# Tap split, product slots and join buffer of the depthwise convolution, and the placement of one weight split at the end of the residual loop

A Trainium2 kernel in raw Bass, reviewed for correctness before it was run.

## The reference

~~~python
import jax, jax.numpy as jnp
from jax import lax
import numpy as np
D_MODEL = 2048
BATCH = 1
SEQ = 256
DEPTH = 2
DEC_BATCH = 8
DEC_SEQ = 8
PAST_LEN = 2048
PAGE_SIZE = 128
N_A_LAYERS = DEPTH // 2
N_B_LAYERS = DEPTH - N_A_LAYERS
CONV_A_WIDTH = 31
FFN_CONV_WIDTH = 3
D_FF = ((8 * D_MODEL // 3 + 255) // 256) * 256
HEAD_DIM = 64
N_HEADS = D_MODEL // HEAD_DIM
N_KV_HEADS = max(1, N_HEADS // 8)
GROUP = N_HEADS // N_KV_HEADS
WINDOW = 128
BLOCK = WINDOW
DN_ALPHA = (2.0 * DEPTH) ** 0.25
DN_BETA = (8.0 * DEPTH) ** -0.25
LN_EPS = 1e-5
NEG_BIG = -1e30
kernel_name = 'yoco_conformer_swa_sink_decoder_step'
def layer_norm(x, g, b):
    xf = x.astype(jnp.float32)
    mu = jnp.mean(xf, axis=-1, keepdims=True)
    var = jnp.mean(jnp.square(xf - mu), axis=-1, keepdims=True)
    y = (xf - mu) * lax.rsqrt(var + LN_EPS) * g.astype(jnp.float32) + b.astype(jnp.float32)
    return y.astype(x.dtype)
def causal_dwconv(u, prev, w, bias):
    ext = jnp.concatenate([prev.astype(u.dtype), u], axis=1)
    y = lax.conv_general_dilated(ext, w[:, None, :].astype(u.dtype), window_strides=(1,), padding='VALID',
                                 dimension_numbers=('NWC', 'WIO', 'NWC'), feature_group_count=u.shape[-1])
    return y + bias, ext[:, -(w.shape[0] - 1):]
def conformer_conv(x, prev, w_in, b_in, w_dw, b_dw, g_n, b_n, w_out, b_out):
    a, gate = jnp.split(x @ w_in + b_in, 2, axis=-1)
    u = a * jax.nn.sigmoid(gate)
    u, new_prev = causal_dwconv(u, prev, w_dw, b_dw)
    u = jax.nn.silu(layer_norm(u, g_n, b_n))
    return u @ w_out + b_out, new_prev
def conv_ffn(x, prev, w_up, w_dw, b_dw, w_down):
    g, v = jnp.split(x @ w_up, 2, axis=-1)
    g, new_prev = causal_dwconv(g, prev, w_dw, b_dw)
    return (jax.nn.gelu(g, approximate=False) * v) @ w_down, new_prev
def alibi_slopes():
    return 2.0 ** (-8.0 * jnp.arange(1, N_HEADS + 1, dtype=jnp.float32) / N_HEADS)
def _band(a, nb):
    a = a.reshape((a.shape[0], nb + 1, BLOCK) + a.shape[2:])
    return jnp.concatenate([a[:, :-1], a[:, 1:]], axis=2)
def sink_window_attention(q, k_ext, v_ext, key_valid, sinks):
    n, t = q.shape[:2]
    if t % BLOCK == 0:
        nb, qb = t // BLOCK, BLOCK
        kb, vb = _band(k_ext, nb), _band(v_ext, nb)
        valid = _band(key_valid[None], nb)[0]
    else:
        nb, qb = 1, t
        kb, vb = k_ext[:, None], v_ext[:, None]
        valid = key_valid[None]
    qg = q.reshape(n, nb, qb, N_KV_HEADS, GROUP, HEAD_DIM)
    s = jnp.einsum('nbqkgd,nbskd->nbkgqs', qg, kb, preferred_element_type=jnp.float32) * (HEAD_DIM ** -0.5)
    dist = WINDOW + jnp.arange(qb)[:, None] - jnp.arange(kb.shape[2])[None, :]
    slopes = alibi_slopes().reshape(N_KV_HEADS, GROUP)[:, :, None, None]
    s = s - slopes * dist.astype(jnp.float32)
    mask = ((dist >= 0) & (dist <= WINDOW))[None] & valid[:, None, :]
    s = jnp.where(mask[:, None, None], s, NEG_BIG)
    sink = sinks.astype(jnp.float32).reshape(N_KV_HEADS, GROUP)[:, :, None, None]
    m = jnp.maximum(jnp.max(s, axis=-1, keepdims=True), sink)
    p = jnp.exp(s - m)
    p = (p / (jnp.sum(p, axis=-1, keepdims=True) + jnp.exp(sink - m))).astype(v_ext.dtype)
    o = jnp.einsum('nbkgqs,nbskd->nbqkgd', p, vb)
    return o.reshape(n, t, N_HEADS * HEAD_DIM)
def trunk(x, conv_a_prev, ffn_prev, k_prev, v_prev, prev_valid, params):
    (a_w_in, a_b_in, a_w_dw, a_b_dw, a_norm_g, a_norm_b, a_w_out, a_b_out, w_kv, b_w_q, b_sinks, b_w_o,
     f_w_up, f_w_dw, f_b_dw, f_w_down, ln_mix_g, ln_mix_b, ln_ffn_g, ln_ffn_b) = params
    n, t = x.shape[:2]
    new_conv_a, new_ffn = [], []
    k_ext = v_ext = key_valid = None
    for l in range(DEPTH):
        if l < N_A_LAYERS:
            mix, st = conformer_conv(x, conv_a_prev[l], a_w_in[l], a_b_in[l], a_w_dw[l], a_b_dw[l],
                                     a_norm_g[l], a_norm_b[l], a_w_out[l], a_b_out[l])
            new_conv_a.append(st)
        else:
            j = l - N_A_LAYERS
            q = (x @ b_w_q[j]).reshape(n, t, N_HEADS, HEAD_DIM)
            mix = sink_window_attention(q, k_ext, v_ext, key_valid, b_sinks[j]) @ b_w_o[j]
        x = layer_norm(DN_ALPHA * x + mix, ln_mix_g[l], ln_mix_b[l])
        f, st = conv_ffn(x, ffn_prev[l], f_w_up[l], f_w_dw[l], f_b_dw[l], f_w_down[l])
        new_ffn.append(st)
        x = layer_norm(DN_ALPHA * x + f, ln_ffn_g[l], ln_ffn_b[l])
        if l == N_A_LAYERS - 1:
            kv = (x @ w_kv).reshape(n, t, 2, N_KV_HEADS, HEAD_DIM)
            k_ext = jnp.concatenate([k_prev.astype(x.dtype), kv[:, :, 0]], axis=1)
            v_ext = jnp.concatenate([v_prev.astype(x.dtype), kv[:, :, 1]], axis=1)
            key_valid = jnp.concatenate([jnp.full((WINDOW,), prev_valid), jnp.ones((t,), dtype=bool)])
    return x, jnp.stack(new_conv_a), jnp.stack(new_ffn), k_ext[:, -WINDOW:], v_ext[:, -WINDOW:]
def setup_inputs(seed: int = 0) -> dict:
    key = jax.random.key(seed)
    ks = jax.random.split(key, 32)
    nrm = lambda k, shape, scale: jax.random.normal(k, shape, dtype=jnp.float32) * scale
    D, F, KVW = D_MODEL, D_FF, N_KV_HEADS * HEAD_DIM
    return {
        'x_prompt': nrm(ks[0], (BATCH, SEQ, D), 1.0),
        'x_sample': nrm(ks[1], (DEC_BATCH, DEC_SEQ, D), 1.0),
        'state_conv_a': nrm(ks[2], (N_A_LAYERS, DEC_BATCH, CONV_A_WIDTH - 1, D), 0.5),
        'state_ffn_conv': nrm(ks[3], (DEPTH, DEC_BATCH, FFN_CONV_WIDTH - 1, F), 1.0),
        'cache_k_win': nrm(ks[4], (DEC_BATCH, WINDOW, N_KV_HEADS, HEAD_DIM), 1.0),
        'cache_v_win': nrm(ks[5], (DEC_BATCH, WINDOW, N_KV_HEADS, HEAD_DIM), 1.0),
        'a_w_in': nrm(ks[6], (N_A_LAYERS, D, 2 * D), D ** -0.5),
        'a_b_in': nrm(ks[7], (N_A_LAYERS, 2 * D), 0.02),
        'a_w_dw': nrm(ks[8], (N_A_LAYERS, CONV_A_WIDTH, D), CONV_A_WIDTH ** -0.5),
        'a_b_dw': nrm(ks[9], (N_A_LAYERS, D), 0.02),
        'a_norm_g': 1.0 + nrm(ks[10], (N_A_LAYERS, D), 0.02),
        'a_norm_b': nrm(ks[11], (N_A_LAYERS, D), 0.02),
        'a_w_out': nrm(ks[12], (N_A_LAYERS, D, D), D ** -0.5 * DN_BETA),
        'a_b_out': nrm(ks[13], (N_A_LAYERS, D), 0.02),
        'w_kv': nrm(ks[14], (D, 2 * KVW), D ** -0.5),
        'b_w_q': nrm(ks[15], (N_B_LAYERS, D, N_HEADS * HEAD_DIM), D ** -0.5),
        'b_sinks': nrm(ks[16], (N_B_LAYERS, N_HEADS), 0.5),
        'b_w_o': nrm(ks[17], (N_B_LAYERS, N_HEADS * HEAD_DIM, D), (N_HEADS * HEAD_DIM) ** -0.5 * DN_BETA),
        'f_w_up': nrm(ks[18], (DEPTH, D, 2 * F), D ** -0.5),
        'f_w_dw': nrm(ks[19], (DEPTH, FFN_CONV_WIDTH, F), FFN_CONV_WIDTH ** -0.5),
        'f_b_dw': nrm(ks[20], (DEPTH, F), 0.02),
        'f_w_down': nrm(ks[21], (DEPTH, F, D), F ** -0.5 * DN_BETA),
        'ln_mix_g': 1.0 + nrm(ks[22], (DEPTH, D), 0.02),
        'ln_mix_b': nrm(ks[23], (DEPTH, D), 0.02),
        'ln_ffn_g': 1.0 + nrm(ks[24], (DEPTH, D), 0.02),
        'ln_ffn_b': nrm(ks[25], (DEPTH, D), 0.02),
    }
def reference(x_prompt, x_sample, state_conv_a, state_ffn_conv, cache_k_win, cache_v_win,
              a_w_in, a_b_in, a_w_dw, a_b_dw, a_norm_g, a_norm_b, a_w_out, a_b_out,
              w_kv, b_w_q, b_sinks, b_w_o, f_w_up, f_w_dw, f_b_dw, f_w_down,
              ln_mix_g, ln_mix_b, ln_ffn_g, ln_ffn_b):
    params = (a_w_in, a_b_in, a_w_dw, a_b_dw, a_norm_g, a_norm_b, a_w_out, a_b_out, w_kv, b_w_q, b_sinks, b_w_o,
              f_w_up, f_w_dw, f_b_dw, f_w_down, ln_mix_g, ln_mix_b, ln_ffn_g, ln_ffn_b)
    bp, dt = x_prompt.shape[0], x_prompt.dtype
    zero_conv_a = jnp.zeros((N_A_LAYERS, bp, CONV_A_WIDTH - 1, D_MODEL), dt)
    zero_ffn = jnp.zeros((DEPTH, bp, FFN_CONV_WIDTH - 1, D_FF), dt)
    zero_kv = jnp.zeros((bp, WINDOW, N_KV_HEADS, HEAD_DIM), dt)
    y_prompt, conv_a_prompt, ffn_conv_prompt, k_win_prompt, v_win_prompt = trunk(
        x_prompt, zero_conv_a, zero_ffn, zero_kv, zero_kv, False, params)
    y_sample, conv_a_sample, ffn_conv_sample, k_win_sample, v_win_sample = trunk(
        x_sample, state_conv_a, state_ffn_conv, cache_k_win, cache_v_win, True, params)
    return (y_prompt, y_sample, conv_a_prompt, ffn_conv_prompt, k_win_prompt, v_win_prompt,
            conv_a_sample, ffn_conv_sample, k_win_sample, v_win_sample)
_drawn_inputs = setup_inputs
def setup_inputs(seed=0):
    import zlib
    import numpy as np
    out = dict(_drawn_inputs(seed))
    spreads = {}
    factors = {'a_b_dw': 5.772,
     'a_norm_g': 8.0,
     'a_norm_b': 8.0,
     'a_b_out': 3.623,
     'b_sinks': 4.59,
     'f_b_dw': 8.0}
    for name, (base, spread) in spreads.items():
        noise = np.random.default_rng([zlib.crc32(name.encode()), seed]).standard_normal(out[name].shape)
        drawn = base * np.exp(spread * noise) if base else spread * noise
        out[name] = __import__('jax').numpy.asarray(drawn.astype(out[name].dtype))
    for name, factor in factors.items():
        out[name] = (out[name] * factor).astype(out[name].dtype)
    return out
~~~

## The kernel before

This version passed the check below.

Parts that the change does not touch are left out, as marked.

~~~python
from contextlib import ExitStack, nullcontext
from collections import namedtuple
import numpy as np
import concourse.bass as bass
from concourse import mybir
F32 = mybir.dt.float32
F32R = mybir.dt.float32r
ALU = mybir.AluOpType
ACT = mybir.ActivationFunctionType
AXX = mybir.AxisListType.X
P = 128
D = 2048
KD = D // P
SEQ = 256
NB, NQ = 8, 8
NS = NB * NQ
T = SEQ + NS
DFF = 5632
KF = DFF // P
HALF = KF // 2
LAYERS = 2
CW = 31
HIST = CW - 1
FW = 3
SEG = 8
NSEG = T // SEG
PSEG = SEQ // SEG
SEGW = HIST + SEG
HD = 64
NH = 32
WINDOW = 128
SKEYS = WINDOW + NQ
ALPHA = float((2.0 * LAYERS) ** 0.25)
EPS = 1e-5
QSCALE = float(HD ** -0.5)
BATCHES = [(0, 1), (1, 2), (2, 4), (4, 8), (8, 12), (12, 16)]
NBT = len(BATCHES)
VECTOR_CENTERS = 3
POOL_TAPS = 14
PROD_SLOTS = 12
DVE_TAPS = CW - POOL_TAPS
MASKED = 1e35
Phase = namedtuple("Phase", "name base groups kt")
def phases():
    out, base = {}, 0
    order = [("w_in", 2 * KD, 8), ("w_out", KD, 8)]
    for l in range(LAYERS):
        if l == 1:
            order += [("w_kv", 4, 8), ("w_q", KD, 8), ("w_o", KD, 8)]
        for h in range(2):
            order += [(f"up{l}{h}", 2 * HALF, 8), (f"down{l}{h}", KD, HALF // 2)]
    for name, groups, kt in order:
        out[name] = Phase(name, base, groups, kt)
        base += groups
    return out
PARAMS = [("b_in", (2 * KD, 1)), ("w_dw", (KD, CW)), ("b_dw", (KD, 1)), ("norm_g", (KD, 1)), ("norm_b", (KD, 1)),
          ("b_out", (KD, 1)), ("f_w_dw", (LAYERS * KF, FW)), ("f_b_dw", (LAYERS * KF, 1)),
          ("mix_g", (LAYERS * KD, 1)), ("mix_b", (LAYERS * KD, 1)), ("ffn_g", (LAYERS * KD, 1)),
          ("ffn_b", (LAYERS * KD, 1)), ("sinks", (NH, 1)), ("sinks_s", (2, 1))]
CONSTS = [("ident", (P,)), ("ones_mean", (P,)), ("ones_tile", (P,)), ("dist", (3, P)), ("dist_s", (SKEYS,)),
# ... lines 61 to 68 left out
def trunk_kernel(nc, io):
# ... lines 70 to 72 left out
    with ExitStack() as ctx:
        def sb(name, shape, dt=F32):
            return ctx.enter_context(nc.sbuf_tensor(name, shape, dt))
        def sem(name):
            return ctx.enter_context(nc.semaphore(name))
        def bank(name):
            return ctx.enter_context(nc.psum_tensor(name, [P, 512], F32))
        xr = sb("xr", [P, KD, T])
        xh = sb("xh", [P, KD, T], F32R)
        xl = sb("xl", [P, KD, T], F32R)
        CHUNK = HALF // 2 * P
        w_raw = sb("w_raw", [P, 4, CHUNK])
        w_hi = sb("w_hi", [P, 4, CHUNK], F32R)
        w_lo = sb("w_lo", [P, 4, CHUNK], F32R)
        params = sb("params", [P, n_params])
        consts = sb("consts", [P, n_consts])
        work = sb("work", [P, 2, T])
        rows4 = sb("rows4", [P, 4, T])
        acc_sum, acc_sq, shift, rstd = (rows4[:, i, :] for i in range(4))
        probs_t = rows4[:, :, :].rearrange("p a b -> p (a b)")[:, 0:6 * P]
        ffn_in = sb("ffn_in", [P, KF, NB, FW - 1])
        ffn_out = sb("ffn_out", [P, KF, NB + 1, FW - 1])
        gate_s = sb("gate_s", [P, NB, FW - 1 + NQ])
        with nc.sbuf_tensor("conv_y", [P, KD, T], F32) as conv_y, \
                nc.sbuf_tensor("u_pad", [P, HIST + T], F32) as u_pad, \
                nc.sbuf_tensor("u_seg", [P, NSEG, SEGW], F32) as u_seg, \
                nc.sbuf_tensor("hist", [P, KD, NB, HIST], F32) as hist, \
                nc.sbuf_tensor("prods", [P, PROD_SLOTS, T], F32) as prods, \
                nc.sbuf_tensor("taps_pool", [P, T], F32) as taps_pool, \
                nc.sbuf_tensor("taps_part", [P, T], F32) as taps_part:
            pass
        with nc.sbuf_tensor("k_t", [P, 2, T], F32) as k_t, \
                nc.sbuf_tensor("kc_t", [P, 2, NB, WINDOW], F32) as kc_t, \
                nc.sbuf_tensor("v_c", [P, NB, 4 * HD], F32) as v_c, \
                nc.sbuf_tensor("v_p", [P, 2, 4 * HD], F32) as v_p, \
                nc.sbuf_tensor("v_n", [P, NB, 4 * HD], F32) as v_n, \
                nc.sbuf_tensor("qo", [P, KD, T], F32) as qo, \
                nc.sbuf_tensor("q_st", [P, 2, SEQ], F32) as q_st, \
                nc.sbuf_tensor("q_s", [P, 2, NB, 8, NQ], F32) as q_s, \
                nc.sbuf_tensor("probs", [P, 2, 3, P], F32) as probs, \
                nc.sbuf_tensor("smx", [P, 6, 6], F32) as smx:
            pass
        hh = sb("hh", [P, HALF, T], F32R)
        hl = sb("hl", [P, HALF, T], F32R)
        acc = [bank("acc0"), bank("acc1")]
        sc = [bank("sc0"), bank("sc1")]
        pt = [bank("pt0"), bank("pt1")]
        ot = bank("ot")
        st = bank("st")
# ... lines 122 to 124 left out
        def const(name):
            a, n, shape = ccols[name]
            v = consts[:, a:a + n]
            return v.rearrange("p (i t) -> p i t", t=shape[1]) if len(shape) == 2 else v
        ident, ones_mean, ones_tile = const("ident"), const("ones_mean"), const("ones_tile")
        v_t = work[:, :, :]
        probs_s = [v[:, 0:4 * SKEYS].rearrange("p (u k) -> p u k", u=4) for v in (
# ... lines 132 to 144 left out
        hist_loaded, state_saved, useg_built = sem("hist_loaded"), sem("state_saved"), sem("useg_built")
        prod_ready, parts_joined = sem("prod_ready"), sem("parts_joined")
        products_summed, sum_taken = sem("products_summed"), sem("sum_taken")
        dve_taps, pool_taps, conv0_done = sem("dve_taps"), sem("pool_taps"), sem("conv0_done")
# ... lines 149 to 184 left out
        def _(sp):
            def load(p, ip, par_, wait=True, chunks=(0, 1)):
                for j in chunks:
                    slot, n = 2 * par_ + j, p.kt * P
                    if wait:
                        sp.wait_ge(lo_ready, splits(p, ip - 1, par_, j) if p.base == 0 and isinstance(ip, int)
                                   else chunk(p, ip, par_, j) - 3)
                    sp.dma_start(w_raw[:, slot, 0:n], io[p.name][2 * ip + par_, :, j * n:(j + 1) * n]
                                 ).then_inc(raw_loaded[slot], 16)
# ... lines 194 to 210 left out
                    sp.dma_start(params[:, :], io["params"]).then_inc(tables_loaded, 16)
                    sp.dma_start(consts[:, :], io["consts"]).then_inc(tables_loaded, 16)
                    sp.dma_start(hist[:, 0, :, :], io["conv_state"][:, 0]).then_inc(hist_loaded, 16)
                    load(p, 1, 1)
                    sp.dma_start(hist[:, 1:KD, :, :], io["conv_state"][:, 1:KD]).then_inc(hist_loaded, 16)
                with sp.Fori(first, p.groups // 2) as ip:
                    load(p, ip, 0)
                    load(p, ip, 1)
            for lo, hi in BATCHES[2:]:
                lo = 0 if lo == 2 else lo
                sp.wait_ge(applied, 4 * KD + hi)
                sp.dma_start(io["y"][:, lo:hi, :], xr[:, lo:hi, :]).then_inc(y_saved, 16)
            sp.wait_ge(y_saved, 16 * (NBT - 2))
        @block.gpsimd
        def _(pool):
            def conv_taps(i, first=False):
                if not first:
                    pool.wait_ge(shift_taken, 1)
                    pool.wait_ge(parts_joined, i)
                for n in range(POOL_TAPS):
                    pool.wait_ge(prod_ready, POOL_TAPS * i + n + 1)
                    if n:
                        pool.wait_ge(pool_taps, POOL_TAPS * i + n)
                    pool.tensor_tensor(taps_pool[:, :], prods[:, n % PROD_SLOTS, :], taps_pool[:, :] if n else shift, ALU.add
                                       ).then_inc(pool_taps, 1)
            pool.wait_ge(zero_ready, 2)
            conv_taps(0, first=True)
            pool.dma_start(ffn_in[:, :, :, :], io["ffn_state"][0]).then_inc(ffn_in_loaded, 16)
            pool.dma_start(io["kc_out"], io["k_cache"][:, NQ:WINDOW, :]).then_inc(kv_saved, 16)
            pool.dma_start(io["vc_out"], io["v_cache"][:, NQ:WINDOW, :]).then_inc(kv_saved, 16)
            with pool.Fori(1, KD - 1) as i:
                conv_taps(i)
            def center(n, src):
                pool.wait_ge(mean_taken, n + 1)
                for lo, hi in BATCHES[VECTOR_CENTERS:]:
                    pool.tensor_tensor(src[:, lo:hi, :], src[:, lo:hi, :], over_tiles(shift, hi - lo), ALU.subtract
                                       ).then_inc(pool_centered, 1)
            center(0, conv_y)
            center(1, xr)
            pool.wait_ge(h_ready, KF)
            pool.dma_start(io["ffn_state_out"][0], ffn_out[:, :, :, :]).then_inc(ffn_out_saved, 16)
            pool.dma_start(ffn_in[:, :, :, :], io["ffn_state"][1]).then_inc(ffn_in_loaded, 16)
            center(2, xr)
            pool.wait_ge(multiplied, 2 * ph["w_kv"].base)
            pool.dma_start(kc_t[:, :, :, :], io["k_cache_t"]).then_inc(cache_loaded, 16)
            pool.dma_start(v_c[:, :, :], io["v_cache"].rearrange("n k c -> k n c")).then_inc(cache_loaded, 16)
            pool.wait_ge(bank_read[0], bank_count(ph["w_kv"], 1))
            pool.wait_ge(bank_read[1], bank_count(ph["w_kv"], 1))
            pool.dma_start(io["k_new"], k_t[:, :, :]).then_inc(kv_saved, 16)
            pool.dma_start(io["v_new"], v_t).then_inc(kv_saved, 16)
            center(3, xr)
            pool.wait_ge(h_ready, 2 * KF)
            pool.dma_start(io["ffn_state_out"][1], ffn_out[:, :, :, :]).then_inc(ffn_out_saved, 16)
            center(4, xr)
            pool.wait_ge(state_saved, 16 * KD)
            pool.wait_ge(kv_saved, 64)
            pool.wait_ge(ffn_out_saved, 32)
        @block.tensor
        def _(pe):
            def project_chunk(p, ip, par_, j, hi, lo, rhs_wait=None):
                slot = 2 * par_ + j
                if j == 0 and not (p.base == 0 and isinstance(ip, int) and ip == 0):
                    pe.wait_ge(bank_read[par_], bank_count(p, ip) - 1)
                pe.wait_ge(lo_ready, splits(p, ip, par_, j))
                for i in range(p.kt):
                    k = j * p.kt + i
                    if rhs_wait is not None:
                        pe.wait_ge(rhs_wait[0], rhs_wait[1] + k + 1)
                    wh, wl = w_hi[:, slot, i * P:(i + 1) * P], w_lo[:, slot, i * P:(i + 1) * P]
# ... lines 280 to 345 left out
            def add_moments(i, between=None):
                first, last = isinstance(i, int) and i == 0, isinstance(i, int) and i == KD - 1
                pe.wait_ge(shifted, i + 1)
                mm = pe.matmul(st[:, 0:T], ones_mean, conv_y[:, i, :], start=first, stop=last)
                if last:
                    mm.then_inc(mean_ready, 1)
# ... lines 352 to 354 left out
                pe.matmul(ot[:, 0:T], ones_mean, work[:, 1, :], start=first, stop=last).then_inc(
                    moments_ready if last else square_added, 1)
            project_first_pair(p, xh, xl, RHS_X)
            project_group(p, 1, 0, xh, xl)
            project_group(p, 1, 1, xh, xl)
            project_chunk(p, 2, 0, 0, xh, xl)
            pe.wait_ge(tables_loaded, 32)
            pe.wait_ge(conv0_done, 1)
            pe.matmul(pt[0][:, 0:T], ones_tile, conv_y[:, 0, :], start=True, stop=True).then_inc(shift_ready, 1)
            project_chunk(p, 2, 0, 1, xh, xl)
            project_group(p, 2, 1, xh, xl)
            add_moments(0)
            with pe.Fori(3, KD) as ip:
                project_group(p, ip, 0, xh, xl)
                project_group(p, ip, 1, xh, xl)
                add_moments(ip - 2)
            def sum_products():
                pe.matmul(pt[0][:, 0:T], ident, shift, start=True, stop=False)
                for n in range(POOL_TAPS):
                    pe.wait_ge(prod_ready, POOL_TAPS * (KD - 1) + n + 1)
                    pe.matmul(pt[0][:, 0:T], ident, prods[:, n % PROD_SLOTS, :], start=False,
                              stop=(n == POOL_TAPS - 1)).then_inc(products_summed, 1)
            add_moments(KD - 2, between=sum_products)
            add_moments(KD - 1)
            project_residual(ph["w_out"], xh, xl, 1, event=RHS_CONV)
            def ffn(l, event):
                for h in range(2):
                    up, down = ph[f"up{l}{h}"], ph[f"down{l}{h}"]
                    if h == 0:
                        project_first_pair(up, xh, xl, event)
                        project_pairs(up, xh, xl)
                        project(down, hh, hl, (h_ready, KF * l))
                    else:
                        project(up, xh, xl, None)
                        project_residual(down, hh, hl, 2 * l + 2, rhs_wait=(h_ready, KF * l + HALF))
            ffn(0, RHS_MIX0)
            p = ph["w_kv"]
            project_first_pair(p, xh, xl, RHS_FFN0)
            project_group(p, 1, 0, xh, xl)
            project_group(p, 1, 1, xh, xl)
            p = ph["w_q"]
            def turn_v():
                pe.wait_ge(bank_read[0], bank_count(ph["w_kv"], 1))
                pe.wait_ge(bank_read[1], bank_count(ph["w_kv"], 1))
                for b in range(2):
                    for a in range(2):
                        pe.transpose(pt[0][:, b * 256 + a * P:b * 256 + (a + 1) * P],
                                     v_t[:, a, b * P:(b + 1) * P], ident)
                for n in range(NB):
                    dst = [sc[0], sc[1], pt[1], ot][n // 2]
                    for a in range(2):
                        tr = pe.transpose(dst[0:NQ, (n % 2) * 256 + a * P:(n % 2) * 256 + (a + 1) * P],
                                          v_t[:, a, SEQ + n * NQ:SEQ + (n + 1) * NQ], ident)
                tr.then_inc(v_transposed, 1)
            def scores(pair, par_, a, first=False):
                t = 2 * pair + par_
                pe.wait_ge(bank_read[par_], bank_count(p, pair))
                if first:
                    pe.wait_ge(v_taken, 1)
                else:
                    pe.wait_ge(scores_read, 2 * t)
                for r in range(2):
                    rows = slice(HD * r, HD * r + HD)
                    pe.matmul(sc[r][:, 0:P], q_st[rows, par_, 0:P], k_t[rows, a, 0:P], start=True, stop=True)
                    pe.matmul(sc[r][:, P:3 * P], q_st[rows, par_, P:2 * P], k_t[rows, a, 0:2 * P],
                              start=True, stop=True).then_inc(scores_ready, 1)
# ... lines 421 to 519 left out
        def _(act):
            def split_hi(p, ip, par_, wait=True, chunks=(0, 1)):
                for j in chunks:
# ... lines 523 to 526 left out
                    act.copy(w_hi[:, slot, 0:n], w_raw[:, slot, 0:n]).then_inc(hi_ready, 1)
            def split_next(p, ip, par_, end, chunks=(0, 1)):
                if not end:
                    split_hi(p, ip + 1, par_, chunks=chunks)
# ... lines 531 to 540 left out
            def square(n, k, src, dst):
                act.wait_ge(shifted, KD * n + k + 1)
                act.activation(dst, src, ACT.Square).then_inc(squared, 1)
            def norm(n, src, fn, g, b, l, nxt, rhs):
                act.wait_ge(mean_ready, n + 1)
                act.copy(shift, st[:, 0:T]).then_inc(mean_taken, 1)
                act.wait_ge(mean_taken, n + 1)
                act.activation(work[:, 0, :], shift, ACT.Square).then_inc(mean_squared, 1)
                act.wait_ge(var_ready, n + 1)
                act.activation(rstd, rstd, ACT.Sqrt, bias=const("eps")).then_inc(std_ready, 1)
# ... lines 551 to 560 left out
            act.wait_ge(zero_ready, 2)
            act.copy(rstd[:, 0:1], shift[:, 0:1])
            split_hi(ph["w_in"], 0, 0, wait=False, chunks=(0,))
            for bt, (lo, hi) in enumerate(BATCHES):
# ... lines 565 to 572 left out
            split_hi(ph["w_in"], 1, 0, chunks=(0,))
            act.activation(rstd[:, 0:1], shift[:, 0:1], ACT.Sigmoid)
            act.wait_ge(tables_loaded, 32)
            p = ph["w_in"]
            act.wait_ge(zero_ready, 1)
            def conv_square(i, first=False):
                if not first:
                    act.wait_ge(square_added, i)
                square(0, i, conv_y[:, i, :], work[:, 1, :])
            def glu(i, end, first=False):
                split_next(p, i, 0, end, chunks=(1,) if first else (0, 1))
                act.wait_ge(multiplied, group_done(p, i, 1))
                act.activation(work[:, 0, :], acc[1][:, 0:T], ACT.Sigmoid, bias=par("b_in")[:, i + KD, :]
                               ).then_inc(bank_read[1], 1)
                if not end:
                    split_next(p, i, 1, end)
                act.wait_ge(bank_read[0], bank_count(p, i))
                if not first:
                    act.wait_ge(dve_taps, DVE_TAPS * i)
                    act.wait_ge(prod_ready, POOL_TAPS * i)
                    act.wait_ge(state_saved, 16 * i)
                if isinstance(i, int):
                    act.wait_ge(hist_loaded, 16 if first else 32)
                windows = bass.AP(u_pad[:, :].tensor, 0, [u_pad[:, :].ap[0], [SEG, PSEG], [1, SEGW]])
                act.copy(u_seg[:, 0:PSEG, :], windows)
                act.copy(u_seg[:, PSEG:NSEG, 0:HIST], hist[:, i, :, :])
                act.copy(u_seg[:, PSEG:NSEG, HIST:SEGW],
                         u_pad[:, HIST + SEQ:HIST + T].rearrange("p (n q) -> p n q", q=NQ)).then_inc(useg_built, 1)
                act.wait_ge(useg_built, i + 1)
                act.dma_start(io["conv_state_out"][:, i], u_seg[:, PSEG - 1:NSEG, SEG:SEGW]).then_inc(state_saved, 16)
                if not first:
                    act.wait_ge(pool_taps, POOL_TAPS * i)
                for n in range(POOL_TAPS):
                    tap = DVE_TAPS + n
                    if n >= PROD_SLOTS:
                        if end:
                            act.wait_ge(products_summed, n - PROD_SLOTS + 1)
                        else:
                            act.wait_ge(pool_taps, POOL_TAPS * i + n - PROD_SLOTS + 1)
                    act.activation(prods[:, n % PROD_SLOTS, :].rearrange("p (s q) -> p s q", q=SEG), u_seg[:, :, tap:tap + SEG],
                                   ACT.Identity, scale=par("w_dw")[:, i, tap:tap + 1]).then_inc(prod_ready, 1)
                if end:
                    split_next(p, i, 1, end, chunks=(0,))
                act.activation(xr[:, i, :], xr[:, i, :], ACT.Identity, bias=par("b_out")[:, i, :], scale=ALPHA)
            def glu_and_square(i, end):
                glu(i, end)
                conv_square(i - 1)
            act.wait_ge(rhs_ready, NBT)
            glu(0, False, first=True)
            glu(1, False)
            conv_square(0, first=True)
            pairs(p, glu_and_square, first=2)
            act.activation(rstd[:, 0:1], const("eps"), ACT.Sqrt)
            act.wait_ge(products_summed, POOL_TAPS)
            act.wait_ge(parts_joined, KD - 1)
            act.copy(taps_pool[:, :], pt[0][:, 0:T]).then_inc(sum_taken, 1)
            conv_square(KD - 1)
            norm(0, conv_y, ACT.Silu, "norm_g", "norm_b", 0, after[p.name], RHS_CONV)
            def weights_only(p):
                def body(ip, end):
                    for par_ in range(2):
                        split_next(p, ip, par_, end)
                pairs(p, body)
            def residual(p, n):
                split_hi(p, 1, 0)
                split_hi(p, 1, 1)
                square(n, 0, xr[:, 0, :], acc_sq)
                square(n, 1, xr[:, 1, :], work[:, 1, :])
                def body(ip, end):
                    split_next(p, ip, 0, end)
                    act.wait_ge(sq_added, (KD - 2) * (n - 1) + 2 * ip - 1)
                    square(n, 2 * ip, xr[:, 2 * ip, :], work[:, 1, :])
                    if not end:
                        split_next(p, ip, 1, end)
                    else:
                        if p.name in after:
                            split_hi(after[p.name], 0, 1, chunks=(0,))
# ... lines 650 to 656 left out
            def ffn(l):
                act.wait_ge(ffn_in_loaded, 16 * (l + 1))
                if l:
                    act.wait_ge(ffn_out_saved, 16 * l)
                    act.wait_ge(kv_saved, 64)
                else:
                    act.wait_ge(state_saved, 16 * KD)
                for h in range(2):
                    p = ph[f"up{l}{h}"]
                    def body(i, end, early=False):
                        if early:
                            split_next(p, i, 0, end, chunks=(0,))
                        f, tile = i + HALF * h, i + KF * l + HALF * h
                        taps = par("f_w_dw")[:, tile, :]
# ... lines 671 to 694 left out
            def take_probs(pair, par_):
                t = 2 * pair + par_
                act.wait_ge(probs_turned, t + 1)
                act.copy(probs_t[:, 0:3 * P], pt[0][:, 0:3 * P])
                act.copy(probs_t[:, 3 * P:6 * P], pt[1][:, 0:3 * P]).then_inc(probs_taken, 1)
            def exponentials(pair, par_, a):
                t = 2 * pair + par_
# ... lines 702 to 739 left out
            for rd in range(NB // 2):
# ... lines 741 to 753 left out
                act.copy(probs_t[:, 0:4 * P], pt[0][:, :])
                act.copy(probs_tn[0:NQ, 0:4 * P], pt[1][0:NQ, :]).then_inc(s_taken, 1)
            act.wait_ge(s_out_read, NB)
            for lo, hi in BATCHES:
# ... lines 758 to 763 left out
        def _(dve):
            def split_lo(p, ip, par_, chunks=(0, 1)):
                for j in chunks:
                    slot, n = 2 * par_ + j, p.kt * P
                    dve.wait_ge(hi_ready, splits(p, ip, par_, j))
                    dve.tensor_tensor(w_lo[:, slot, 0:n], w_raw[:, slot, 0:n], w_hi[:, slot, 0:n],
                                      ALU.subtract).then_inc(lo_ready, 1)
            def split_next(p, ip, par_, end, chunks=(0, 1)):
                if not end:
                    split_lo(p, ip + 1, par_, chunks)
# ... lines 774 to 825 left out
            dve.memset(u_pad[:, 0:HIST], 0.0).then_inc(zero_ready, 1)
            dve.memset(shift, 0.0).then_inc(zero_ready, 1)
            split_lo(ph["w_in"], 0, 0, chunks=(0,))
            for bt in range(NBT):
# ... lines 830 to 839 left out
            def gate(i):
                dve.wait_ge(bank_read[1], bank_count(p, i))
                dve.scalar_tensor_tensor(u_pad[:, HIST:HIST + T], acc[0][:, 0:T], par("b_in")[:, i, :], work[:, 0, :],
                                         ALU.add, ALU.mult).then_inc(bank_read[0], 1)
            def conv_taps(i, first=False):
                dve.wait_ge(useg_built, i + 1)
                sums = [b[:, 0:T].rearrange("p (s q) -> p s q", q=SEG) for b in sc]
                w = par("w_dw")[:, i, :]
                steps = DVE_TAPS * i
                dve.tensor_scalar(sums[0], u_seg[:, :, 0:SEG], w[:, 0:1], par("b_dw")[:, i, :], ALU.mult, ALU.add
                                  ).then_inc(dve_taps, 1)
                if not first:
                    dve.wait_ge(shifted, i)
                dve.tensor_scalar(sums[1], u_seg[:, :, 1:1 + SEG], w[:, 1:2], None, ALU.mult).then_inc(dve_taps, 1)
                for tap in range(2, DVE_TAPS):
                    dst = sums[tap % 2]
                    dve.wait_ge(dve_taps, steps + tap - 1)
                    dve.scalar_tensor_tensor(dst, u_seg[:, :, tap:tap + SEG], w[:, tap:tap + 1], dst,
                                             ALU.mult, ALU.add).then_inc(dve_taps, 1)
            def conv(i, end):
                split_next(p, i, 0, end)
                gate(i)
                if not end:
                    split_next(p, i, 1, end)
                join(i - 1)
                conv_taps(i)
            def join(i, done=shifted):
                dve.wait_ge(dve_taps, DVE_TAPS * (i + 1))
                if isinstance(i, int) and i == KD - 1:
                    dve.wait_ge(sum_taken, 1)
                else:
                    dve.wait_ge(pool_taps, POOL_TAPS * (i + 1))
                dve.tensor_tensor(taps_part[:, :], sc[0][:, 0:T], taps_pool[:, :], ALU.add).then_inc(parts_joined, 1)
                dve.wait_ge(parts_joined, i + 1)
                dve.tensor_tensor(conv_y[:, i, :], sc[1][:, 0:T], taps_part[:, :], ALU.add).then_inc(done, 1)
            split_next(p, 0, 0, False, chunks=(1,))
            gate(0)
            split_next(p, 0, 1, False)
            conv_taps(0, first=True)
            split_next(p, 1, 0, False)
            gate(1)
            join(0, conv0_done)
            split_next(p, 1, 1, False)
            dve.wait_ge(shift_ready, 1)
            dve.tensor_scalar(shift, pt[0][:, 0:T], -1.0, None, ALU.mult).then_inc(shift_taken, 1)
            dve.wait_ge(shift_taken, 1)
            dve.tensor_tensor(conv_y[:, 0, :], conv_y[:, 0, :], shift, ALU.add).then_inc(shifted, 1)
            conv_taps(1)
            pairs(p, conv, first=2)
            join(KD - 1)
            split_next(p, KD - 1, 1, True, chunks=(0,))
            norm(0, conv_y, after[p.name], RHS_CONV)
            def add_projection(p, ip, par_, scale):
                k = 2 * ip + par_
                dve.wait_ge(multiplied, group_done(p, ip, par_))
                dve.scalar_tensor_tensor(xr[:, k, :], xr[:, k, :], scale, acc[par_][:, 0:T],
                                         ALU.mult, ALU.add).then_inc(bank_read[par_], 1)
            def residual(p, scale, n, side_by_side=True):
                if side_by_side:
                    split_next(p, 0, 0, False, chunks=(0,))
                add_projection(p, 0, 0, scale)
                split_next(p, 0, 0, False, chunks=(1,) if side_by_side else (0, 1))
                add_projection(p, 0, 1, scale)
                split_next(p, 0, 1, False)
                dve.wait_ge(shift_ready, n + 1)
                dve.tensor_copy(shift, st[:, 0:T]).then_inc(shift_taken, 1)
                dve.wait_ge(shift_taken, n + 1)
                dve.tensor_tensor(xr[:, 0:2, :], xr[:, 0:2, :], over_tiles(shift, 2), ALU.subtract
                                  ).then_inc(shifted, 2)
                dve.wait_ge(shifted, KD * n + 2)
                dve.tensor_tensor(acc_sum, xr[:, 0, :], xr[:, 1, :], ALU.add).then_inc(sum_added, 1)
                dve.wait_ge(squared, KD * n + 2)
                dve.tensor_tensor(acc_sq, acc_sq, work[:, 1, :], ALU.add).then_inc(sq_added, 1)
                def body(ip, end):
                    for par_ in range(2):
                        k = 2 * ip + par_
                        if end and par_ == 1:
                            dve.scalar_tensor_tensor(xr[:, k, :], xr[:, k, :], scale, shift, ALU.mult, ALU.subtract
                                                     ).then_inc(shifted, 1)
                            if p.name in after:
                                split_lo(after[p.name], 0, 1, chunks=(0,))
                            dve.wait_ge(multiplied, group_done(p, ip, par_))
                            dve.wait_ge(shifted, KD * (n + 1))
                            dve.tensor_tensor(xr[:, k, :], xr[:, k, :], acc[par_][:, 0:T], ALU.add
                                              ).then_inc(bank_read[par_], 1)
                            break
                        add_projection(p, ip, par_, scale)
                        dve.wait_ge(bank_read[par_], bank_count(p, ip))
                        dve.tensor_tensor(xr[:, k, :], xr[:, k, :], shift, ALU.subtract).then_inc(shifted, 1)
                        split_next(p, ip, par_, end)
                        dve.wait_ge(shifted, KD * n + k + 1)
                        dve.wait_ge(sum_added, (KD - 2) * (n - 1) + k - 1)
                        dve.tensor_tensor(acc_sum, acc_sum, xr[:, k, :], ALU.add).then_inc(sum_added, 1)
                        dve.wait_ge(squared, KD * n + k + 1)
                        dve.wait_ge(sq_added, (KD - 2) * (n - 1) + k - 1)
                        dve.tensor_tensor(acc_sq, acc_sq, work[:, 1, :], ALU.add).then_inc(sq_added, 1)
                pairs(p, body, first=1)
            def residual_only(p, scale):
                def body(ip, end):
                    for par_ in range(2):
                        add_projection(p, ip, par_, scale)
                        split_next(p, ip, par_, end)
                pairs(p, body)
            residual(ph["w_out"], 1.0, 1)
            norm(1, xr, after["w_out"], RHS_MIX0)
            def ffn(l, n_norm, rhs):
                if l:
                    dve.wait_ge(kv_saved, 64)
                else:
                    dve.wait_ge(state_saved, 16 * KD)
                for h in range(2):
                    p = ph[f"up{l}{h}"]
                    def body(i, end, early=False):
                        if early:
                            split_next(p, i, 0, end, chunks=(0,))
                        tile = i + KF * l + HALF * h
                        taps = par("f_w_dw")[:, tile, :]
# ... lines 957 to 959 left out
                        dve.scalar_tensor_tensor(gy[:, 1:SEQ], acc[0][:, 0:SEQ - 1], taps[:, 1:2], gy[:, 1:SEQ],
                                                 ALU.mult, ALU.add).then_inc(taps_done, 1)
                        dve.scalar_tensor_tensor(gy_s, gate_s[:, :, 1:1 + NQ], taps[:, 1:2], gy_s,
                                                 ALU.mult, ALU.add).then_inc(taps_done, 1)
                        dve.wait_ge(taps_done, 3 * tile + 1)
                        dve.scalar_tensor_tensor(gy[:, 2:SEQ], acc[0][:, 0:SEQ - 2], taps[:, 0:1], gy[:, 2:SEQ],
                                                 ALU.mult, ALU.add).then_inc(taps_done, 1)
                        dve.wait_ge(taps_done, 3 * tile + 2)
                        dve.scalar_tensor_tensor(gy_s, gate_s[:, :, 0:NQ], taps[:, 0:1], gy_s,
                                                 ALU.mult, ALU.add).then_inc(bank_read[0], 1)
                        split_next(p, i, 0, end, chunks=(1,) if early else (0, 1))
                        dve.wait_ge(multiplied, group_done(p, i, 1))
                        dve.wait_ge(gelu_done, tile + 1)
                        dve.tensor_tensor(work[:, 1, :], gy, acc[1][:, 0:T], ALU.mult).then_inc(bank_read[1], 1)
                        split_next(p, i, 1, end)
                        dve.wait_ge(h_hi_ready, tile + 1)
                        dve.tensor_tensor(hl[:, i, :], work[:, 1, :], hh[:, i, :], ALU.subtract).then_inc(h_ready, 1)
# ... lines 977 to 992 left out
            def softmax_max(pair, par_, a):
# ... lines 994 to 997 left out
                for r in range(2):
                    dve.wait_ge(scores_ready, 2 * t + r + 1)
                    dve.scalar_tensor_tensor(probs[:, r, :, :].rearrange("p a b -> p (a b)"), dist,
                                             const("negslope")[:, 8 * a + 8 * r + t, :], sc[r][:, 0:3 * P],
                                             ALU.mult, ALU.add).then_inc(scores_read, 1)
                dve.wait_ge(scores_read, 2 * t + 2)
                dve.tensor_reduce(rowmax, probs[:, :, :, :].rearrange("p a b c -> p (a b) c"), AXX, ALU.max
# ... lines 1005 to 1012 left out
            def softmax_divide(pair, par_):
                t = 2 * pair + par_
                dve.wait_ge(exp_done, t + 1)
                dve.tensor_tensor(denom, rowsum, sinkexp, ALU.add).then_inc(softmax_step, 1)
                dve.wait_ge(softmax_step, 10 * t + 5)
                dve.reciprocal(rdenom, denom).then_inc(softmax_step, 1)
# ... lines 1019 to 1071 left out
            for rd in range(NB // 2):
# ... lines 1073 to 1095 left out
                dve.wait_ge(s_exp_done, rd + 1)
                dve.tensor_tensor(denom, rowsum, sinkexp, ALU.add).then_inc(s_step, 1)
                dve.wait_ge(s_step, 9 * rd + 4)
                dve.reciprocal(rdenom, denom).then_inc(s_step, 1)
# ... lines 1100 to 1109 left out
_OUT = {
# ... lines 1111 to 1146 left out
def kernel(**inputs):
# ... lines 1148 to 1187 left out
    for name, v in arrays.items():
        v = np.ascontiguousarray(v)
        feed[f"in_{name}"] = v
        io[name] = nc.dram_tensor(f"in_{name}", v.shape, F32, kind="ExternalInput").ap()
    for name, shape in _OUT.items():
        io[name] = nc.dram_tensor(f"out_{name}", shape, F32, kind="ExternalOutput").ap()
# ... lines 1194 to 1209 left out
~~~

## The change

The 31 taps are redistributed: 18 run on VectorE in PSUM, and 13 are scaled by ScalarE and summed by GpSimd, or by TensorE for the last tile. Each of the 13 products gets its own slot in `prods`. ScalarE can then refill a slot as soon as GpSimd has consumed that tap of the previous tile, instead of waiting for the whole tile or wrapping a ring. The join sums in place in `taps_pool`, so `taps_part` goes away and pays for the extra slot. At the end of each residual projection, half of the next phase's low-part split moves behind the moment accumulation, so the moments finish earlier.

~~~diff
--- before.py
+++ after.py
@@ -35,10 +35,9 @@
 QSCALE = float(HD ** -0.5)
 BATCHES = [(0, 1), (1, 2), (2, 4), (4, 8), (8, 12), (12, 16)]
 NBT = len(BATCHES)
 VECTOR_CENTERS = 3
-POOL_TAPS = 14
-PROD_SLOTS = 12
+POOL_TAPS = 13
 DVE_TAPS = CW - POOL_TAPS
 MASKED = 1e35
 Phase = namedtuple("Phase", "name base groups kt")
 def phases():
@@ -96,11 +95,10 @@
         with nc.sbuf_tensor("conv_y", [P, KD, T], F32) as conv_y, \
                 nc.sbuf_tensor("u_pad", [P, HIST + T], F32) as u_pad, \
                 nc.sbuf_tensor("u_seg", [P, NSEG, SEGW], F32) as u_seg, \
                 nc.sbuf_tensor("hist", [P, KD, NB, HIST], F32) as hist, \
-                nc.sbuf_tensor("prods", [P, PROD_SLOTS, T], F32) as prods, \
-                nc.sbuf_tensor("taps_pool", [P, T], F32) as taps_pool, \
-                nc.sbuf_tensor("taps_part", [P, T], F32) as taps_part:
+                nc.sbuf_tensor("prods", [P, POOL_TAPS, T], F32) as prods, \
+                nc.sbuf_tensor("taps_pool", [P, T], F32) as taps_pool:
             pass
         with nc.sbuf_tensor("k_t", [P, 2, T], F32) as k_t, \
                 nc.sbuf_tensor("kc_t", [P, 2, NB, WINDOW], F32) as kc_t, \
                 nc.sbuf_tensor("v_c", [P, NB, 4 * HD], F32) as v_c, \
@@ -225,14 +223,14 @@
         def _(pool):
             def conv_taps(i, first=False):
                 if not first:
                     pool.wait_ge(shift_taken, 1)
-                    pool.wait_ge(parts_joined, i)
+                    pool.wait_ge(shifted, i)
                 for n in range(POOL_TAPS):
                     pool.wait_ge(prod_ready, POOL_TAPS * i + n + 1)
                     if n:
                         pool.wait_ge(pool_taps, POOL_TAPS * i + n)
-                    pool.tensor_tensor(taps_pool[:, :], prods[:, n % PROD_SLOTS, :], taps_pool[:, :] if n else shift, ALU.add
+                    pool.tensor_tensor(taps_pool[:, :], prods[:, n, :], taps_pool[:, :] if n else shift, ALU.add
                                        ).then_inc(pool_taps, 1)
             pool.wait_ge(zero_ready, 2)
             conv_taps(0, first=True)
             pool.dma_start(ffn_in[:, :, :, :], io["ffn_state"][0]).then_inc(ffn_in_loaded, 16)
@@ -371,9 +369,9 @@
             def sum_products():
                 pe.matmul(pt[0][:, 0:T], ident, shift, start=True, stop=False)
                 for n in range(POOL_TAPS):
                     pe.wait_ge(prod_ready, POOL_TAPS * (KD - 1) + n + 1)
-                    pe.matmul(pt[0][:, 0:T], ident, prods[:, n % PROD_SLOTS, :], start=False,
+                    pe.matmul(pt[0][:, 0:T], ident, prods[:, n, :], start=False,
                               stop=(n == POOL_TAPS - 1)).then_inc(products_summed, 1)
             add_moments(KD - 2, between=sum_products)
             add_moments(KD - 1)
             project_residual(ph["w_out"], xh, xl, 1, event=RHS_CONV)
@@ -599,18 +597,13 @@
                 act.copy(u_seg[:, PSEG:NSEG, HIST:SEGW],
                          u_pad[:, HIST + SEQ:HIST + T].rearrange("p (n q) -> p n q", q=NQ)).then_inc(useg_built, 1)
                 act.wait_ge(useg_built, i + 1)
                 act.dma_start(io["conv_state_out"][:, i], u_seg[:, PSEG - 1:NSEG, SEG:SEGW]).then_inc(state_saved, 16)
-                if not first:
-                    act.wait_ge(pool_taps, POOL_TAPS * i)
                 for n in range(POOL_TAPS):
                     tap = DVE_TAPS + n
-                    if n >= PROD_SLOTS:
-                        if end:
-                            act.wait_ge(products_summed, n - PROD_SLOTS + 1)
-                        else:
-                            act.wait_ge(pool_taps, POOL_TAPS * i + n - PROD_SLOTS + 1)
-                    act.activation(prods[:, n % PROD_SLOTS, :].rearrange("p (s q) -> p s q", q=SEG), u_seg[:, :, tap:tap + SEG],
+                    if not first:
+                        act.wait_ge(pool_taps, POOL_TAPS * (i - 1) + n + 1)
+                    act.activation(prods[:, n, :].rearrange("p (s q) -> p s q", q=SEG), u_seg[:, :, tap:tap + SEG],
                                    ACT.Identity, scale=par("w_dw")[:, i, tap:tap + 1]).then_inc(prod_ready, 1)
                 if end:
                     split_next(p, i, 1, end, chunks=(0,))
                 act.activation(xr[:, i, :], xr[:, i, :], ACT.Identity, bias=par("b_out")[:, i, :], scale=ALPHA)
@@ -623,9 +616,9 @@
             conv_square(0, first=True)
             pairs(p, glu_and_square, first=2)
             act.activation(rstd[:, 0:1], const("eps"), ACT.Sqrt)
             act.wait_ge(products_summed, POOL_TAPS)
-            act.wait_ge(parts_joined, KD - 1)
+            act.wait_ge(shifted, KD - 1)
             act.copy(taps_pool[:, :], pt[0][:, 0:T]).then_inc(sum_taken, 1)
             conv_square(KD - 1)
             norm(0, conv_y, ACT.Silu, "norm_g", "norm_b", 0, after[p.name], RHS_CONV)
             def weights_only(p):
@@ -868,11 +861,11 @@
                 if isinstance(i, int) and i == KD - 1:
                     dve.wait_ge(sum_taken, 1)
                 else:
                     dve.wait_ge(pool_taps, POOL_TAPS * (i + 1))
-                dve.tensor_tensor(taps_part[:, :], sc[0][:, 0:T], taps_pool[:, :], ALU.add).then_inc(parts_joined, 1)
+                dve.tensor_tensor(taps_pool[:, :], sc[0][:, 0:T], taps_pool[:, :], ALU.add).then_inc(parts_joined, 1)
                 dve.wait_ge(parts_joined, i + 1)
-                dve.tensor_tensor(conv_y[:, i, :], sc[1][:, 0:T], taps_part[:, :], ALU.add).then_inc(done, 1)
+                dve.tensor_tensor(conv_y[:, i, :], sc[1][:, 0:T], taps_pool[:, :], ALU.add).then_inc(done, 1)
             split_next(p, 0, 0, False, chunks=(1,))
             gate(0)
             split_next(p, 0, 1, False)
             conv_taps(0, first=True)
@@ -925,15 +918,17 @@
                             break
                         add_projection(p, ip, par_, scale)
                         dve.wait_ge(bank_read[par_], bank_count(p, ip))
                         dve.tensor_tensor(xr[:, k, :], xr[:, k, :], shift, ALU.subtract).then_inc(shifted, 1)
-                        split_next(p, ip, par_, end)
+                        split_next(p, ip, par_, end, chunks=(0,) if end else (0, 1))
                         dve.wait_ge(shifted, KD * n + k + 1)
                         dve.wait_ge(sum_added, (KD - 2) * (n - 1) + k - 1)
                         dve.tensor_tensor(acc_sum, acc_sum, xr[:, k, :], ALU.add).then_inc(sum_added, 1)
                         dve.wait_ge(squared, KD * n + k + 1)
                         dve.wait_ge(sq_added, (KD - 2) * (n - 1) + k - 1)
                         dve.tensor_tensor(acc_sq, acc_sq, work[:, 1, :], ALU.add).then_inc(sq_added, 1)
+                        if end:
+                            split_next(p, ip, par_, end, chunks=(1,))
                 pairs(p, body, first=1)
             def residual_only(p, scale):
                 def body(ip, end):
                     for par_ in range(2):
~~~

## The check

The check is the build for the chip, then a run in the instruction-level simulator with its race detector on. The run must end, and the outputs must be finite and agree with the reference within bounds. The ways it can end:

A. it passes
B. a data race: two accesses to the same memory (SBUF, PSUM or DRAM) that nothing orders, a PSUM bank conflict among them
C. a semaphore race: a wait that different increments can meet, or an increment or clear that is not ordered with a wait and can change what the wait sees
D. deadlock or hang: instructions wait on each other for ever, whether the build finds the cycle, the simulator stops, or the run times out
E. NaN or inf turns up in an output or on the way
F. wrong values: finite, but they differ from the reference by more than the check allows
G. a read of memory that was never written or still holds another tile's data, or an access out of bounds
H. the build refuses the kernel: no space, an operand or instruction that the hardware rules do not allow, or a check of the builder such as low-precision accumulation
I. the chip stops the program with an error

## The review, before the run

**`taps_pool`, the riskiest place.** It used to be free after the first join instruction. The second one now reads it as well: `dve.tensor_tensor(conv_y[:, i, :], sc[1][:, 0:T], taps_pool[:, :], ALU.add).then_inc(done, 1)`. A release on `parts_joined` would therefore come too early.
- GpSimd now waits with `pool.wait_ge(shifted, i)`. `join(i-1)` raises `shifted` to i for i >= 2.
- For i = 1, `join(0, conv0_done)` does not touch `shifted`. The count of 1 comes from the later in-place add on `conv_y[:, 0, :]`. That add follows `conv0_done`, the TensorE matmul, `shift_ready` and `shift_taken`, so both reads of join 0 are over.
- The last tile is written by ScalarE after `act.wait_ge(shifted, KD - 1)`, that is 15, which is the second instruction of `join(14)`. `join(15)` waits for `sum_taken`.
- Inside a join, `dve.wait_ge(parts_joined, i + 1)` orders the in-place write before the second read. The skill's VectorE page says that such a same-engine read needs a semaphore, and it has one.

**`prods`.** Slot n of tile i overwrites tile i-1. The wait is `pool_taps >= 13*(i-1)+n+1`, exactly the increment of the GpSimd add that read the slot.
- For i = 1 the thresholds are 1 to 13. For i = 15 they are 183 to 195, and GpSimd makes 13*15 = 195 increments over tiles 0 to 14.
- Tile 15 is read by TensorE after `prod_ready` 196 to 208, and ScalarE makes 13*16 = 208. No slot is refilled inside a tile, so dropping the inner `products_summed` waits is sound.
- The single wait `products_summed >= 13` matches 13 matmuls.

**Tap coverage.** VectorE does taps 0 to 17 and ScalarE does 18 to 30, which makes 31. With 18 taps the banks alternate evenly. `steps + tap - 1` still names the completion of tap-2. The join waits for 18*(i+1).
- `sc[0]` is rewritten only after the `parts_joined` wait.
- `sc[1]` is rewritten only after `shifted >= i`.

**`u_seg`.** Rewriting waits for `dve_taps >= 18*i`, `prod_ready >= 13*i` and `state_saved >= 16*i`. GpSimd never reads it, so removing the whole-tile `pool_taps` wait exposes nothing there.

**Deadlock in the convolution.** At tile i ScalarE needs GpSimd's tile i-1. That needs the earlier products and `shifted >= i-1`, made by `join(i-2)` before VectorE's `conv_taps(i-1)`. ScalarE has already waited for those taps. For i = 2, the shift chain needs the weight splits and the Sigmoid issued in glu(1), before the blocking waits. No cycle found.

**Space and overlay.** The old total is 12+1+1 rows of T and the new one 13+1, each row 1280 bytes, so the footprint is equal. `prods` keeps its start.
- `hl` reaches over part of `prods`. VectorE writes it only after join 15, which follows `sum_taken` and so all TensorE reads. GpSimd's last reads are covered by the `pool_taps` wait in join 14.
- The attention buffers that reach `prods[12]` are used much later.

**Residual tail.** The order of `lo_ready` increments stays (group 0, chunk 0), (group 0, chunk 1), (group 1, chunk 0): the moved call runs before the `par_ == 1` pass and its `split_lo`.
- VectorE now waits for `squared` of k = 14 before chunk 1. ScalarE issues `split_next(p, ip, 0, end)` for both chunks before that square.
- The square's `sq_added` threshold, 14(n-1)+13, is already met after k = 13. Nothing in this chain needs the delayed chunk.
- Only loads for the following pair are delayed. The reuse of `w_lo` is still behind `multiplied` in `add_projection`.

**Numerics and legality.** Only the grouping of fp32 sums changes. The in-place add has identical patterns and one PSUM input. The index expression `POOL_TAPS * (i - 1) + n + 1` is linear, like others already in the loops.

Least trust goes to `taps_pool` at the tile 0 to 1 handover, where `shifted` stands in for `conv0_done`; it closes by the chain above. A remaining small risk is an omitted line that still names `taps_part` or `PROD_SLOTS`, or an omitted `split_next` branch that behaves unexpectedly.

A 92%, B 3%, C 1%, D 1.5%, E 0.3%, F 0.7%, G 0.3%, H 1%, I 0.2%

Forecast: A.

## The result

The version passed the check.

## Why

The pass shows that the build, the race detector and the numeric bounds accepted this version. The reasons below are read from the code. No variant with a slip is shown, so every broken version described here is not run.

**The in-place join.** `taps_pool` is now read by both instructions of `join`, where the second one used to read `taps_part`. Its release therefore moved from the first instruction's increment to the second's.
- GpSimd waits with `pool.wait_ge(shifted, i)` before it refills the buffer. For i from 2 up, `shifted` reaches i only when the second add of `join(i - 1)` completes.
- For i = 1, `join(0, conv0_done)` does not raise `shifted`. The kept line `pool.wait_ge(shift_taken, 1)` already lies behind `conv0_done`, the TensorE matmul and `shift_ready`, and the first `shifted` increment comes later still.
- ScalarE's copy for the last tile waits with `act.wait_ge(shifted, KD - 1)`, which is 15 and is met by `join(14)`.
- Slip: keeping `pool.wait_ge(parts_joined, i)`. From tile 2 on, GpSimd's first add could write `taps_pool` while VectorE's second add still reads it (not run).
- Slip: dropping `dve.wait_ge(parts_joined, i + 1)` inside the join. The second add would read the first one's result with no wait between them (not run).

**One slot per product.** ScalarE refills slot n of `prods` after `act.wait_ge(pool_taps, POOL_TAPS * (i - 1) + n + 1)`. GpSimd's add of tap n for tile i - 1 raises the count to exactly that value.
- For tile 1 the thresholds are 1 to 13. For tile 15 they are 183 to 195, and GpSimd makes 13 * 15 = 195 increments.
- Tile 15 is read by TensorE behind `prod_ready` 196 to 208, and ScalarE makes 208 increments in all. No slot is written twice within a tile, so the old inner waits on `products_summed` had nothing left to guard.
- Slip: leaving out the `+ 1`. The slot's last reader would be unordered with the refill (not run).
- Slip: 12 slots with the inner waits removed. Tap 12 would land on a slot that may still hold an unread product of the same tile (not run).

**Tap counts.** `DVE_TAPS` becomes 31 - 13 = 18, and every threshold shown on these counts is written with the names, so 18 * i and 13 * i follow. `dve.wait_ge(dve_taps, steps + tap - 1)` still names the completion of tap - 2, which last wrote the same bank.

**No cycle.** At tile i, from 2 up, ScalarE waits for GpSimd's tile i - 1, which waits for `shifted` at i - 1. VectorE produces that in `join(i - 2)`, or for i = 2 in the add of `shift` to `conv_y[:, 0, :]`, ahead of `conv_taps(i - 1)`, whose taps ScalarE has already waited for with `act.wait_ge(dve_taps, DVE_TAPS * i)`.

**Space.** Old rows are 12 + 1 + 1 and new rows 13 + 1, each 1280 bytes per partition. The sum is unchanged.

**Residual tail.** In the last trip the two `split_next` calls stay in chunk order and both precede the `par_ == 1` pass, so the order of `lo_ready` increments is kept. The delayed chunk follows a wait on `squared` for k = 14. ScalarE's square needs `sq_added` at 14(n - 1) + 13, which VectorE reaches with k = 13, before the delay.

**Not settled.** The pass does not show how much time the change gains or how close the outputs came to the bounds. The end branches of `split_next` and the place where `sum_products` runs inside `add_moments` lie in lines left out, so the no-cycle argument there rests on the pass.

## On a chip

The ordering rests on semaphores attached to the producing instructions, as the code shows, but nothing shown is a run on a chip. The Trainium skill's page on SBUF says that a VectorE instruction with two SBUF inputs contends with a GpSimd instruction that reads SBUF. The subtraction in `split_lo` is such an instruction, while the taps and the joins take one tensor from SBUF. Nothing shown measures how that meets GpSimd's sums in time.

## The review in hindsight

The forecast was right. The deciding step was the statement about `taps_pool`: "A release on `parts_joined` would therefore come too early." The review then followed all three users of the buffer and found that GpSimd and ScalarE had both moved to `shifted`. The second deciding step was the slot arithmetic, 1 to 13 for tile 1 and 183 to 195 for tile 15 against 195 increments.

The place it trusted least was not the weakest. It named the handover from tile 0 to tile 1, "where `shifted` stands in for `conv0_done`". GpSimd's kept `pool.wait_ge(shift_taken, 1)` alone already puts both reads of join 0 in the past. The new wait on `shifted` carries the weight from tile 2 on, where nothing else shown would hold GpSimd back from the second add.

The slack it gave to an omitted line naming `taps_part` or `PROD_SLOTS` was a fair reserve, and the pass closes it.

## What to carry to other kernels

When a scratch buffer is removed and a step becomes in-place, list every later reader of the surviving buffer, and check that each writer's wait covers all of them, as the wait on the second add's increment does here. Check the first and last trips apart from the loop, since they may raise another semaphore, as `conv0_done` does here. When one whole-tile wait becomes a wait per slot, compute the threshold for the first and last tile and compare it with the total of increments. Keep a semaphore between two VectorE instructions where the second reads what the first wrote: the Trainium skill's page on VectorE reports stale reads without one.
